# A change to a kernel

A Trainium2 kernel in Tile for eight cores. Each change is traced through the code before it is run; then its result is given, and at the end why.

## The inputs

From the reference program:

~~~python
D_MODEL = 2048
BATCH = 1
SEQ = 256
DEPTH = 1
GRID_W = 64
CTX_LEN = 256
EPS = 1e-6
POOL_GROUPS = 4
POOL_WINDOWS = (2, 4, 8, 16)
POOL_W = D_MODEL // 2
POOL_GC = POOL_W // POOL_GROUPS
POOL_OUT = D_MODEL // POOL_GROUPS
FOUR_GROUPS = 4
FOUR_W = D_MODEL // 2
FOUR_GC = FOUR_W // FOUR_GROUPS
D_SSD = D_MODEL
HEAD_DIM = 64
SSD_HEADS = D_SSD // HEAD_DIM
SSD_GROUPS = 4
HEADS_PER_GROUP = SSD_HEADS // SSD_GROUPS
D_STATE = 128
CONV_W = 5
CHUNK = 128
D_FF = ((8 * D_MODEL // 3 + 255) // 256) * 256
XBC = D_SSD + 2 * SSD_GROUPS * D_STATE
SSD_IN = XBC + 2 * SSD_HEADS
Z_OFF = SSD_IN
POOL_OFF = Z_OFF + D_SSD
FOUR_OFF = POOL_OFF + POOL_W
GATE_OFF = FOUR_OFF + FOUR_W
N_IN = GATE_OFF + 3 * D_MODEL
kernel_name = "hybrid_pool_fourier_ssd_prefix_dit"
_drawn_inputs = setup_float32
def setup_float32(seed: int = 0) -> dict:
    key = jax.random.key(0)
    ks = jax.random.split(key, 26)
    f32 = jnp.float32
    nrm = lambda k, shape, s: jax.random.normal(k, shape, f32) * s
    dt0 = jnp.exp(jax.random.uniform(ks[12], (DEPTH, 2, SSD_HEADS), f32, math.log(1e-3), math.log(1e-1)))
    return {
        "x": nrm(ks[0], (BATCH, SEQ, D_MODEL), 1.0),
        "c": nrm(ks[1], (BATCH, D_MODEL), 1.0),
        "ctx": nrm(ks[2], (BATCH, CTX_LEN, D_MODEL), 1.0),
        "c_ctx": nrm(ks[3], (D_MODEL,), 1.0),
        "w_ada": nrm(ks[4], (DEPTH, D_MODEL, 6 * D_MODEL), 0.5 * D_MODEL ** -0.5),
        "b_ada": nrm(ks[5], (DEPTH, 6 * D_MODEL), 0.01),
        "norm_mix_w": 1.0 + nrm(ks[6], (DEPTH, D_MODEL), 0.05),
        "norm_ffn_w": 1.0 + nrm(ks[7], (DEPTH, D_MODEL), 0.05),
        "w_in": nrm(ks[8], (DEPTH, D_MODEL, N_IN), D_MODEL ** -0.5),
        "conv_w": nrm(ks[9], (DEPTH, CONV_W, XBC), CONV_W ** -0.5),
        "conv_b": nrm(ks[10], (DEPTH, XBC), 0.01),
        "a_log": jnp.log(jax.random.uniform(ks[11], (DEPTH, 2, SSD_HEADS), f32, 1.0, 16.0)),
        "dt_bias": dt0 + jnp.log(-jnp.expm1(-dt0)),
        "d_skip": 1.0 + nrm(ks[13], (DEPTH, SSD_HEADS), 0.1),
        "ssd_norm_w": 1.0 + nrm(ks[14], (DEPTH, D_SSD), 0.05),
        "w_ssd_out": nrm(ks[15], (DEPTH, D_SSD, D_MODEL), D_SSD ** -0.5),
        "w_pool": nrm(ks[16], (DEPTH, POOL_GROUPS, POOL_GC, POOL_OUT), POOL_GC ** -0.5),
        "pool_scale": 1.0 + nrm(ks[17], (DEPTH, D_MODEL), 0.05),
        "w_fourier": nrm(ks[18], (DEPTH, FOUR_W, D_MODEL), FOUR_W ** -0.5),
        "w_out": nrm(ks[19], (DEPTH, D_MODEL, D_MODEL), D_MODEL ** -0.5),
        "w_ffn_gate": nrm(ks[20], (DEPTH, D_MODEL, D_FF), D_MODEL ** -0.5),
        "w_ffn_up": nrm(ks[21], (DEPTH, D_MODEL, D_FF), D_MODEL ** -0.5),
        "w_ffn_down": nrm(ks[22], (DEPTH, D_FF, D_MODEL), D_FF ** -0.5),
        "final_norm_w": 1.0 + nrm(ks[23], (D_MODEL,), 0.05),
    }
def setup_float32(seed=0):
    import zlib
    import numpy as np
    out = dict(_drawn_inputs(seed))
    spreads = {}
    factors = {'ctx': 5.477,
     'c_ctx': 5.234,
     'b_ada': 4.558,
     'norm_mix_w': 3.438,
     'norm_ffn_w': 3.723,
     'conv_b': 59.61,
     'd_skip': 200.0,
     'ssd_norm_w': 23.834,
     'pool_scale': 6.794}
    for name, (base, spread) in spreads.items():
        noise = np.random.default_rng([zlib.crc32(name.encode()), seed]).standard_normal(out[name].shape)
        drawn = base * np.exp(spread * noise) if base else spread * noise
        out[name] = __import__('jax').numpy.asarray(drawn.astype(out[name].dtype))
    for name, factor in factors.items():
        out[name] = (out[name] * factor).astype(out[name].dtype)
    return out
def setup_inputs():
    return {k: jnp.asarray(v).astype(jnp.bfloat16) for k, v in setup_float32(0).items()}
~~~

## The kernel

This version passes the check below. Parts that the changes do not touch are left out, as marked.

~~~python
import numpy as np
import ml_dtypes
from concourse import mybir
import concourse.bass as bass
BF = mybir.dt.bfloat16
F32 = mybir.dt.float32
ACT = mybir.ActivationFunctionType
ALU = mybir.AluOpType
ET = mybir.EngineType
RG = [list(range(8))]
EPS = 1e-6
CORE = ("core_a", "core_b", "hbm")
def input_shard_spec():
    return {
        "w_ssd_out": (None, None, CORE),
        "w_fourier": (None, None, CORE),
        "w_out": (None, None, CORE),
        "w_ffn_gate": (None, None, CORE),
        "w_ffn_up": (None, None, CORE),
        "w_ffn_down": (None, CORE, None),
    }
def _box(n, w):
    i = np.arange(n)
    lo = np.clip(i - w // 2, 0, n)
    hi = np.clip(i + (w - w // 2), 0, n)
    m = np.zeros((n, n))
    for r in range(n):
        m[r, lo[r]:hi[r]] = 1.0 / (hi[r] - lo[r])
    return m
def _constants():
    b16 = ml_dtypes.bfloat16
    t = np.arange(128)
    U = (t[:, None] <= t[None, :]).astype(np.float32)
    L = (t[:, None] >= t[None, :]).astype(np.float32)
    tri = np.concatenate([U, np.ones((128, 128), np.float32), L], axis=1).astype(b16)
    a = 2 * np.pi * np.outer(np.arange(256), np.arange(256)) / 256
    C, S = np.cos(a) / 16, np.sin(a) / 16
    kc = np.zeros((8, 128, 2, 512), b16)
    cc = np.zeros((8, 128, 2, 512), b16)
    for r in range(8):
        if r % 2 == 0:
            k1, k2, c1, c2 = C, S, C, -S
        else:
            w = (2, 4, 8, 16)[r // 2]
            k1 = (np.kron(_box(4, w), _box(64, w)) - np.eye(256)).T
            k2, c1, c2 = np.zeros((256, 256)), np.eye(256), np.zeros((256, 256))
        kc[r] = np.concatenate([k1, k2], axis=1).reshape(2, 128, 512).transpose(1, 0, 2)
        cc[r] = np.concatenate([c1, c2], axis=1).reshape(2, 128, 512).transpose(1, 0, 2)
    selc = np.zeros((128, 8), np.float32)
    for h in range(4):
        selc[[h, 32 + h], h] = 1
        selc[[64 + h, 96 + h], 4 + h] = 1
    return tri, np.eye(128).astype(b16), kc, cc, selc.astype(b16)
def bc(ap, axis, shape):
    return ap.unsqueeze(axis).to_broadcast(shape)
def kernel(tc, ins, outs):
    nc = tc.nc
    PE, V, A, G = nc.tensor, nc.vector, nc.scalar, nc.gpsimd
    out = outs[0]
    tri_c, id_c, kc_c, cc_c, selc_c = [nc.inline_tensor(c, name=n) for c, n in zip(_constants(), ("k_tri", "k_id", "k_kc", "k_cc", "k_selc"))]
    pid = nc.sync.partition_id()
    pidA = nc.scalar.partition_id()
    grp = pid // 2
    grpP = nc.tensor.partition_id() // 2
    loads = []
    held = []
    sizes = []
    def after(later, earlier, why):
        tc.add_manual_dep(later.ins, earlier.ins.name, mybir.DependencyInfo(mybir.DependencyClass.Sync, mybir.DependencyReason.DATA), reason=why)
    def load(o, i):
        ins_ = nc.sync.dma_start(out=o, in_=i)
        size = int(np.prod(o.shape)) * 2
        sizes.append(size)
        total = 0
        for n in range(len(loads) - 1, -1, -1):
            total += sizes[n]
            if total + size > 1700000:
                after(ins_, loads[n], "few loads in flight")
                break
        while held:
            after(ins_, held.pop(), "exchange first")
        loads.append(ins_)
        return ins_
    with tc.tile_pool(name="big", bufs=1) as big, tc.tile_pool(name="sm", bufs=1) as sm, \
            tc.tile_pool(name="ps", bufs=8, space=bass.MemoryType.PSUM) as pp, \
            tc.manual_schedule(engines={ET.PE, ET.SP, ET.DVE, ET.Activation, ET.Pool}):
        def B(name, shape, off, dt=BF):
            return big.tile(shape, dt, name=name, offset=off)
        def T(name, shape, dt=BF, tag=None):
            return sm.tile(shape, dt, name=name, tag=tag or name)
        def PS(name, shape, dt=F32):
            return pp.tile(shape, dt, name=name, tag="bank")
        def mm(o, l, r, start=False, stop=False):
            return PE.matmul(o, l, r, start=start, stop=stop, skip_group_check=True)
        w1 = B("w1", [128, 16, 512], 0)
        wz = B("wz", [128, 16, 256], 16384)
        wpf = B("wpf", [128, 16, 256], 24576)
        adaS = [32768, 40960, 49152, 73728]
        wssd = B("wssd", [128, 16, 256], 81920)
        wfour = B("wfour", [128, 8, 256], 90112)
        wpool = B("wpool", [128, 2, 256], 94208)
        wout = B("wout", [128, 16, 256], 99328)
        xraw = B("xraw", [128, 2, 2048], 107520)
        craw = B("craw", [128, 2, 2048], 115712)
        xnT = B("xnT", [128, 16, 512], 123904)
        ada1 = B("ada1", [128, 16, 512], 140288)
        rows = T("rows", [48, 128])
        rowsA = T("rowsA", [16, 128])
        V.memset(rows[:], 0.0)
        cv = T("cv", [128, 2, 16])
        nc.scalar.dma_start(out=cv[:, 0, :], in_=ins["c"][0].rearrange("(p k) -> p k", p=128))
        nc.scalar.dma_start(out=cv[:, 1, :], in_=ins["c_ctx"].rearrange("(p k) -> p k", p=128))
        ident = T("ident", [128, 128])
        nc.scalar.dma_start(out=ident[:], in_=id_c[:])
        ones_c = T("ones_c", [128, 1])
        V.memset(ones_c[:], 1.0)
        warm = T("warm", [128, 1])
        A.activation(warm[:], ones_c[:], ACT.Silu)
        bada = ins["b_ada"][0].rearrange("(c n) -> c n", c=6)
        for j in range(2):
            nc.scalar.dma_start(out=rowsA[6 * j:6 * j + 6, :], in_=bada[:, bass.ds(pidA * 256 + j * 128, 128)])
        nc.scalar.dma_start(out=rowsA[12:14, :], in_=ins["norm_mix_w"][0][bass.ds(pidA * 256, 256)].rearrange("(j p) -> j p", p=128))
        nc.scalar.dma_start(out=rowsA[14:16, :], in_=ins["norm_ffn_w"][0][bass.ds(pidA * 256, 256)].rearrange("(j p) -> j p", p=128))
        small = []
        def ld(out, in_):
            small.append((out, in_))
        def rowld(r0, vec, off, n):
            ld(rows[r0:r0 + n, :], vec[bass.ds(off, n * 128)].rearrange("(j p) -> j p", p=128))
        brow = T("brow", [1, 288])
        V.memset(brow[0:1, 16:32], 0.0)
        cbrow = T("cbrow", [1, 384])
        for ct in range(4):
            off = pid * 256 + ct * 128 if ct < 2 else 2048 + (ct - 2) * 512 + grp * 128
            ld(rows[16 + 5 * ct:21 + 5 * ct, :], ins["conv_w"][0][:, bass.ds(off, 128)])
            if ct >= 2:
                rowld(36 + ct, ins["conv_b"][0], off, 1)
        ld(cbrow[0:1, 0:256], ins["conv_b"][0][bass.ds(pid * 256, 256)].unsqueeze(0))
        ld(cbrow[0:1, 256:384], ins["conv_b"][0][bass.ds(2048 + grp * 128, 128)].unsqueeze(0))
        for i, n in enumerate(("dt_bias", "a_log")):
            ld(brow[0:1, 8 * i:8 * i + 8], ins[n][0][:, bass.ds(pid * 4, 4)].unsqueeze(0))
        ld(brow[0:1, 16:20], ins["d_skip"][0][bass.ds(pid * 4, 4)].unsqueeze(0))
        ld(brow[0:1, 32:288], ins["final_norm_w"][bass.ds(pid * 256, 256)].unsqueeze(0))
        rows2 = T("rows2", [4, 128])
        ld(rows2[0:2, :], ins["ssd_norm_w"][0][bass.ds(pid * 256, 256)].rearrange("(j p) -> j p", p=128))
        ld(rows2[2:4, :], ins["pool_scale"][0][bass.ds(pid * 256, 256)].rearrange("(j p) -> j p", p=128))
        selc = T("selc", [128, 8])
        ld(selc[:], selc_c[:])
        trib = T("trib", [128, 384])
        ld(trib[:], tri_c[:])
        tri = T("tri", [128, 384], F32)
        kc = T("kc", [128, 2, 512], tag="cs4")
        cc_ = T("cc", [128, 2, 512], tag="cc")
        def load2(o, i, n=2):
            load(o, i)
            for _ in range(n):
                if small:
                    a, b = small.pop(0)
                    nc.sync.dma_start(out=a, in_=b)
        kp = lambda ap: ap.rearrange("(k p) n -> p k n", p=128)
        pk = lambda ap: ap.rearrange("(p k) n -> p k n", p=128)
        win = kp(ins["w_in"][0])
        wada = pk(ins["w_ada"][0])
        for tt in range(2):
            load(xraw[:, tt, :], ins["x"][0][tt * 128:(tt + 1) * 128, :])
        for ch in (1, 0):
            for h in range(2):
                load2(ada1[:, 8 * h:8 * h + 8, ch * 256:(ch + 1) * 256], wada[:, 8 * h:8 * h + 8, bass.ds(ch * 2048 + pid * 256, 256)], 2 * (ch == 0))
        load2(w1[:, 0:8, 0:256], win[:, 0:8, bass.ds(pid * 256, 256)], 3)
        ones_r = T("ones_r", [1, 128])
        V.memset(ones_r[:], 1.0)
        ones_m = T("ones_m", [128, 128])
        V.memset(ones_m[:], 1.0)
        neghalf = T("neghalf", [128, 2], F32)
        G.memset(neghalf[:], -0.5)
        e8 = T("e8", [128, 8], F32)
        G.memset(e8[:], float(np.e))
        class Exchange:
            def __init__(self, *dsts):
                self.cm = tc.collective(replica_groups=RG, shared_outs=list(dsts), sems=len(dsts))
                self.cc = self.cm.__enter__()
                self.n = 0
                self.open = []
            def send(self, dst, src, pattern="R p f -> S p R f", how="repeat"):
                sem = self.cc.sems[self.n]
                self.n += 1
                self.open.append((sem, self.cc.remote_dma_broadcast_einops(dst, src, remote_sem=sem, **{how: pattern}), dst))
            def wait(self, n=1):
                for _ in range(n):
                    sem, inc, dst = self.open.pop(0)
                    self.cc.wait_inc(sem, inc, acquire=[dst])
            def close(self):
                self.cm.__exit__(None, None, None)
        def hilo(dst, src):
            V.tensor_copy(dst[:, 0:2], src)
            return V.tensor_tensor(dst[:, 2:4], src, dst[:, 0:2], ALU.subtract)
        adag = T("adag", [128, 8, 8], F32)
        xa = Exchange(adag[:])
        cs = T("cs", [128, 16, 2])
        ss = T("ss", [128, 4, 2], F32)
        junk = B("junk", [128, 2048], 57344)
        junk2 = B("junk2", [128, 2048], 61440)
        rst = T("rst", [128, 4], F32)
        def sumsq(i, raw, tt):
            V.scalar_tensor_tensor(junk[:, 0:960], raw[:, tt, 0:960], 1.0, raw[:, tt, 0:960], ALU.mult, ALU.mult, accum_out=ss[:, i, 0:1])
            A.activation(junk2[:, 0:1088], raw[:, tt, 960:2048], ACT.Square, accum_out=ss[:, i, 1:2])
        def rnorm(i, raw, tt):
            V.tensor_scalar(rst[:, i:i + 1], ss[:, i, 0:1], ss[:, i, 1:2], 2048 * EPS, ALU.add, ALU.add)
            G.tensor_tensor(rst[:, i:i + 1], rst[:, i:i + 1], neghalf[:, 0:1], ALU.pow)
            V.tensor_scalar(raw[:, tt, :], raw[:, tt, :], rst[:, i:i + 1], float(np.sqrt(2048.0)), ALU.mult, ALU.mult)
        def xpose(raw, c0):
            for k2 in range(8):
                tp = PS("tp", [128, 2, 256], BF)
                for kk in range(2):
                    for tt in range(2):
                        k = 2 * k2 + kk
                        PE.transpose(tp[:, kk, tt * 128:(tt + 1) * 128], raw[:, tt, k * 128:(k + 1) * 128], ident[:])
                dst = xnT[:, 2 * k2:2 * k2 + 2, c0:c0 + 256]
                if k2 in (1, 4, 6):
                    A.copy(dst, tp[:])
                else:
                    last = V.tensor_copy(dst, tp[:])
            return last
        sumsq(0, xraw, 0)
        rnorm(0, xraw, 0)
        sumsq(1, xraw, 1)
        A.activation(cs[:].rearrange("p k v -> p v k"), cv[:], ACT.Silu)
        colpA = PS("colpA", [128, 16], BF)
        PE.transpose(colpA[:], rowsA[:], ident[0:16, 0:16])
        colsA = T("colsA", [128, 16], F32)
        V.tensor_copy(colsA[:], colpA[:])
        bada_col = lambda ch: colsA[:, 0:12].rearrange("p (j c) -> p c j", c=6)[:, ch, :]
        rnorm(1, xraw, 1)
        adav = T("adav", [128, 2, 4], F32)
        sc_t = T("sc_t", [128, 2, 2], F32)
        for ch in (1, 0):
            ap1 = PS("ap1", [128, 2, 2])
            for j in range(2):
                for k in range(16):
                    mm(ap1[:, j, :], ada1[:, k, ch * 256 + j * 128:ch * 256 + (j + 1) * 128], cs[:, k, :], start=(j == 0 and k == 0), stop=(k == 15))
            for j in range(2):
                if ch == 1:
                    V.tensor_scalar(sc_t[:, j, :], ap1[:, j, :], bada_col(1)[:, j:j + 1], 1.0, ALU.add, ALU.add)
                    V.tensor_scalar(adav[:, j, 0::2], sc_t[:, j, :], colsA[:, 12 + j:13 + j], None, ALU.mult)
                else:
                    adone = V.tensor_scalar(adav[:, j, 1::2], ap1[:, j, :], bada_col(0)[:, j:j + 1], None, ALU.add)
            if ch == 1:
                xpose(xraw, 0)
        xa.send(adag[:], adav[:].rearrange("p j v -> p (j v)"))
        xa.wait()
        xa.close()
        adat = lambda k, v: adag[:, k // 2, 4 * (k % 2) + v:4 * (k % 2) + v + 1]
        load2(w1[:, 8:16, 0:256], win[:, 8:16, bass.ds(pid * 256, 256)], 3)
        held[:] = [adone]
        for tt in range(2):
            load2(craw[:, tt, :], ins["ctx"][0][tt * 128:(tt + 1) * 128, :])
        load2(w1[:, :, 256:384], win[:, :, bass.ds(grp * 128 + 2048, 128)], 9)
        wdt = T("wdt", [128, 16, 8])
        for d in range(2):
            load2(wdt[:, :, 4 * d:4 * d + 4], win[:, :, bass.ds(pid * 4 + 3072 + 32 * d, 4)], 4)
        load2(w1[:, :, 384:512], win[:, :, bass.ds(grp * 128 + 2560, 128)])
        for h in range(2):
            load(wz[:, 8 * h:8 * h + 8, :], win[:, 8 * h:8 * h + 8, bass.ds(pid * 256 + 3136, 256)])
        for h in range(2):
            load(wpf[:, 8 * h:8 * h + 8, :], win[:, 8 * h:8 * h + 8, bass.ds(grp * 256 - (pid % 2) * 1024 + 6208, 256)])
        hT = B("hT", [128, 16, 512], 140288)
        def modulate(c0, v, plan):
            for k in range(16):
                o, i, a, b = hT[:, k, c0:c0 + 256], xnT[:, k, c0:c0 + 256], adat(k, v), adat(k, v + 1)
                e = plan[k % len(plan)]
                if e == "A":
                    A.activation(o, i, ACT.Identity, scale=a, bias=b)
                else:
                    {"V": V, "G": G}[e].tensor_scalar(o, i, a, b, ALU.mult, ALU.add)
        modulate(0, 0, "VVG")
        uT = T("uT", [128, 4, 260])
        uTc = T("uTc", [128, 3, 260])
        for u in (uT, uTc):
            G.memset(u[:, :, 0:2], 0.0)
            G.memset(u[:, :, 258:260], 0.0)
        def proj(uo, c0, cts):
            n = len(cts)
            p_ = PS("pj", [128, 2, 256])
            for k in range(16):
                for i, ct in enumerate(cts):
                    mm(p_[:, i, :], w1[:, k, ct * 128:(ct + 1) * 128], hT[:, k, c0:c0 + 256], start=(i == 0 and k == 0), stop=(k == 15))
            A.copy(uo[:, cts[0]:cts[0] + n, 2:258], p_[:, 0:n, :])
        dtp = PS("dtp", [128, 4, 8])
        def dtproj(tts):
            for tt in tts:
                for k in range(16):
                    mm(dtp[:, tt, :], hT[:, k, tt * 128:(tt + 1) * 128], wdt[:, k, :], start=(tt == 0 and k == 0), stop=(k == 15))
        colp = PS("colp", [128, 48], BF)
        PE.transpose(colp[:], rows[:], ident[0:48, 0:48])
        cols = T("cols", [128, 48], F32)
        V.tensor_copy(cols[:], colp[:])
        diag = T("diag", [128, 15, 128], tag="dg")
        def mkdiag(a, b):
            for i in range(a, b):
                V.tensor_scalar(diag[:, i, :], ident[:], cols[:, 16 + i:17 + i], None, ALU.mult)
        mkdiag(0, 10)
        sumsq(2, craw, 0)
        sumsq(3, craw, 1)
        rnorm(2, craw, 0)
        rnorm(3, craw, 1)
        proj(uT, 0, [0, 1])
        def conv_t(uo, dst):
            p_ = PS("cvp", [128, 2, 256])
            for tt in range(2):
                mm(p_[:, tt, :], ones_r[:], cbrow[0:1, 0:256], start=(tt == 0))
            for tt in range(2):
                for ct in range(2):
                    for tap in range(5):
                        mm(p_[:, tt, ct * 128:(ct + 1) * 128], uo[:, ct, tap + tt * 128:tap + tt * 128 + 128], diag[:, 5 * ct + tap, :], stop=(ct == 1 and tap == 4))
            A.activation(dst[:], p_[:], ACT.Silu)
        xs = T("xs", [128, 2, 256], tag="xs")
        xc = T("xc", [128, 2, 256], tag="xc")
        conv_t(uT, xs)
        proj(uT, 0, [2])
        xpose(craw, 256)
        modulate(256, 2, "VAVVG")
        load(kc[:], kc_c[bass.ds(pid, 1)].rearrange("o p a b -> p (o a) b"))
        load(cc_[:], cc_c[bass.ds(pid, 1)].rearrange("o p a b -> p (o a) b"))
        wgs = []
        ada2 = []
        def load_wg(i):
            wgs.append(B("wg%d" % i, [128, 16, 256], 57344 + 8192 * i))
            for h in range(2):
                load(wgs[i][:, 8 * h:8 * h + 8, :], win[:, 8 * h:8 * h + 8, bass.ds(pid * 256 + 7232 + 2048 * i, 256)])
        def load_ada2(i):
            t_ = B("ada2_%d" % i, [128, 16, 256], adaS[i])
            ada2.append(t_)
            for h in range(2):
                load(t_[:, 8 * h:8 * h + 8, :], wada[:, 8 * h:8 * h + 8, bass.ds((3, 4, 2, 5)[i] * 2048 + pid * 256, 256)])
        load_wg(0)
        load_wg(1)
        load_ada2(0)
        load_ada2(1)
        load_wg(2)
        load(wpool[:], ins["w_pool"][0][bass.ds(grp, 1), :, bass.ds((pid % 2) * 256, 256)].rearrange("o (c p) e -> p (o c) e", p=128))
        load(wfour[:], kp(ins["w_fourier"][0]))
        for h in range(2):
            load(wssd[:, 8 * h:8 * h + 8, :], kp(ins["w_ssd_out"][0])[:, 8 * h:8 * h + 8, :])
        load_ada2(2)
        for h in range(2):
            load(wout[:, 8 * h:8 * h + 8, :], kp(ins["w_out"][0])[:, 8 * h:8 * h + 8, :])
        xown = T("xown", [128, 2, 256])
        load(xown[:], ins["x"][0].rearrange("(a p) d -> p a d", p=128)[:, :, bass.ds(pid * 256, 256)])
        bcp = PS("bcp", [128, 288])
        mm(bcp[:], ones_r[:], brow[:], start=True, stop=True)
        brd = T("brd", [128, 288], F32)
        V.tensor_copy(brd[:, 0:20], bcp[:, 0:20])
        A.copy(brd[:, 32:288], bcp[:, 32:288])
        nega = T("nega", [128, 8], F32)
        G.tensor_tensor(nega[:], e8[:], brd[:, 8:16], ALU.pow)
        sel = B("sel", [128, 8, 128], 123904)
        G.tensor_copy(sel[:], bc(selc[:], 2, [128, 8, 128]))
        G.tensor_copy(tri[:], trib[:])
        mkdiag(10, 15)
        def conv_col(e, ct, acc):
            w = lambda tap: cols[:, 16 + 5 * ct + tap:17 + 5 * ct + tap]
            e.tensor_scalar(acc[:], uT[:, ct, 0:256], w(0), 0.0, ALU.mult, ALU.add)
            for tap in range(1, 5):
                src = uT[:, ct, tap:tap + 256]
                if e is V:
                    V.scalar_tensor_tensor(acc[:], src, w(tap), acc[:], ALU.mult, ALU.add)
                else:
                    G.tensor_scalar(gtmp[:], src, w(tap), 0.0, ALU.mult, ALU.add)
                    G.tensor_tensor(acc[:], acc[:], gtmp[:], ALU.add)
        gtmp = T("gtmp", [128, 256], F32)
        accB = T("accB", [128, 256], F32)
        accC = T("accC", [128, 256], F32)
        conv_col(G, 2, accB)
        proj(uTc, 256, [0, 1])
        dtproj((0, 1, 2, 3))
        dtv = T("dtv", [128, 4, 8], F32)
        tmp8 = T("tmp8", [128, 4, 8], F32)
        V.tensor_tensor(dtv[:], dtp[:], bc(brd[:, 0:8], 1, [128, 4, 8]), ALU.add)
        V.scalar_tensor_tensor(tmp8[:], dtv[:], -1.0, dtv[:], ALU.mult, ALU.min)
        A.activation(tmp8[:], tmp8[:], ACT.Exp)
        A.activation(tmp8[:], tmp8[:], ACT.Ln, bias=1.0)
        V.scalar_tensor_tensor(dtv[:], dtv[:], 0.0, tmp8[:], ALU.max, ALU.add)
        da2 = T("da2", [128, 2, 128], F32)
        G.memset(da2[:], 0.0)
        dac = T("dac", [128, 2, 8], F32)
        for tt in range(2):
# ... lines 386 to 388 left out
        V.scalar_tensor_tensor(dac[:], dtv[:, 2:4, :], -1.0, bc(nega[:], 1, [128, 2, 8]), ALU.mult, ALU.mult)
        q4 = lambda t_, st: t_[:, st, :].rearrange("p (h q) -> p h q", q=64)
        xd = [B("xd%d" % d, [128, 2, 256], 134144 + 1024 * d) for d in range(2)]
        xw = [B("xw%d" % d, [128, 2, 256], 136192 + 1024 * d) for d in range(2)]
        xk = B("xk", [128, 2, 256], 138240)
        for st in range(2):
            G.tensor_tensor(q4(xk, st), q4(xs, st), bc(brd[:, 16:20], 2, [128, 4, 64]), ALU.mult)
            for d in range(2):
                G.tensor_tensor(q4(xd[d], st), q4(xs, st), bc(dtv[:, st, 4 * d:4 * d + 4], 2, [128, 4, 64]), ALU.mult)
        proj(uTc, 256, [2])
        proj(uT, 0, [3])
        conv_col(V, 3, accC)
        conv_t(uTc, xc)
        Bc = T("Bc", [128, 2, 128])
        p_ = PS("bct", [128, 2, 128])
        for tt in range(2):
            mm(p_[:, tt, :], ones_r[:], cbrow[0:1, 256:384], start=(tt == 0))
        for tt in range(2):
            for tap in range(5):
                mm(p_[:, tt, :], uTc[:, 2, tap + tt * 128:tap + tt * 128 + 128], diag[:, 10 + tap, :], stop=(tap == 4))
        A.activation(Bc[:], p_[:], ACT.Silu)
        BC = T("BC", [128, 2, 256])
        for i, acc in enumerate((accB, accC)):
            A.activation(BC[:, i, :], acc[:], ACT.Silu, bias=cols[:, 38 + i:39 + i])
        rp = PS("rp", [128, 256])
        mm(rp[0:64, :], da2[:, 0, 0:64], tri[:, 0:256], start=True)
# ... lines 415 to 417 left out
        R = T("R", [128, 256])
# ... lines 419 to 433 left out
        def zproj(j):
            for k in range(16):
                mm(zp[:, j, :], wz[:, k, j * 128:(j + 1) * 128], hT[:, k, 0:256], start=(j == 0 and k == 0), stop=(k == 15))
# ... lines 437 to 495 left out
        zproj(1)
        A.activation(tz[:], zp[:], ACT.Tanh, scale=0.5)
        sz = T("sz", [128, 2, 256], tag="sz")
        V.scalar_tensor_tensor(sz[:], tz[:], 1.0, zp[:], ALU.add, ALU.mult)
        uf = B("uf", [128, 2, 256], 129024)
        p_ = PS("pf", [128, 2, 256])
        for tt in range(2):
            for k in range(16):
                mm(p_[:, tt, :], hT[:, k, tt * 128:(tt + 1) * 128], wpf[:, k, :], start=(tt == 0 and k == 0), stop=(k == 15))
        A.copy(uf[:], p_[:])
        hs = PS("hs", [128, 2, 256])
        for d in range(2):
            for st in range(2):
                mm(hs[:, d, :], Bc[:, st, :], xw[d][:, st, :], start=(d == 0 and st == 0), stop=(st == 1))
        hst = T("hst", [128, 2, 256])
        A.copy(hst[:], hs[:])
        th = T("th", [128, 3, 2, 256])
        def gates(i):
            p_ = PS("gt", [128, 2, 256])
            for j in range(2):
                for k in range(16):
                    mm(p_[:, j, :], wgs[i][:, k, j * 128:(j + 1) * 128], hT[:, k, 0:256], start=(j == 0 and k == 0), stop=(k == 15))
            A.activation(th[:, i], p_[:], ACT.Tanh, scale=0.5)
        gf = B("gf", [128, 2, 512], 132096)
        for ct in range(2):
            p_ = PS("gp", [128, 512])
            for tt in range(2):
                mm(p_[:], uf[:, tt, ct * 128:(ct + 1) * 128], kc[:, tt, :], start=(tt == 0), stop=(tt == 1))
            A.copy(gf[:, ct, :], p_[:])
        gates(0)
        fp = PS("fp", [128, 2, 256])
        for o in range(2):
            for ct in range(2):
                for i in range(2):
                    mm(fp[:, o, :], cc_[:, ct, i * 256 + o * 128:i * 256 + (o + 1) * 128], gf[:, ct, i * 256:(i + 1) * 256], start=(o == 0 and ct == 0 and i == 0), stop=(ct == 1 and i == 1))
        f0 = T("f0", [128, 2, 256])
        A.copy(f0[:], fp[:])
        xb.send(fl(Fg), f0[:].rearrange("p c t -> p (c t)"))
        yp = PS("yp", [128, 2, 256])
        first = True
        for pr in range(2):
            for st in range(2):
                mm(yp[:, pr, st * 128:(st + 1) * 128], xk[:, st, pr * 128:(pr + 1) * 128], ident[:], start=first)
                first = False
        for pr in range(2):
            for i in range(2):
                h = 2 * pr + i
                o = yp[64 * i:64 * i + 64, pr, :]
                hc = slice(h * 64, h * 64 + 64)
                mm(o, xd[0][:, 0, hc], Ef0[:, h, :])
                mm(o[:, 128:256], xd[0][:, 1, hc], Ef1[:, h, :])
                mm(o[:, 0:128], xd[1][:, 0, hc], Eb0[:, h, :])
                mm(o, xd[1][:, 1, hc], Eb1[:, h, :])
                mm(o, hst[:, 0, hc], eA[:, h, :])
                mm(o, hst[:, 1, hc], eA[:, 4 + h, :], stop=True)
        colp2 = PS("colp2", [128, 4], BF)
        PE.transpose(colp2[:], rows2[:], ident[0:4, 0:4])
        cols2 = T("cols2", [128, 4], F32)
        V.tensor_copy(cols2[:], colp2[:])
        yz = T("yz", [128, 2, 256])
        V.tensor_tensor(yz[:], yp[:], sz[:], ALU.mult)
        sq = T("sq", [128, 2, 256])
        V.tensor_tensor(sq[:], yz[:], yz[:], ALU.mult)
        y0 = T("y0", [128, 260])
        y1 = T("y1", [128, 256])
        V.tensor_scalar(y0[:, 0:256], yz[:, 0, :], cols2[:, 0:1], 0.5, ALU.mult, ALU.mult)
        V.tensor_scalar(y1[:], yz[:, 1, :], cols2[:, 1:2], 0.5, ALU.mult, ALU.mult)
        av = T("av", [128, 4, 2], F32)
        def ada_part(i):
            p2 = PS("ap2", [128, 2])
            for j in range(2):
                for k in range(16):
                    mm(p2[:, j:j + 1], ada2[i][:, k, j * 128:(j + 1) * 128], cs[:, k, 0:1], start=(j == 0 and k == 0), stop=(k == 15))
            V.tensor_tensor(av[:, i, :], p2[:], bada_col((3, 4, 2, 5)[i]), ALU.add)
        ada_part(0)
        bfo = T("bfo", [128, 2])
        V.tensor_copy(bfo[:], av[:, 0, :])
        ada_part(1)
        Af = T("Af", [128, 2], F32)
        V.scalar_tensor_tensor(Af[:], av[:, 1, :], 1.0, colsA[:, 14:16], ALU.add, ALU.mult)
        ssp = PS("ssp", [128, 2])
        for tt in range(2):
            for j in range(2):
                mm(ssp[:, tt:tt + 1], sq[:, j, tt * 128:(tt + 1) * 128], ones_c[:], start=(tt == 0 and j == 0), stop=(j == 1))
        ydone = hilo(y0[:, 256:260], ssp[:])
        xb.send(Y0[:], y0[:])
        xb.send(Y1[:], y1[:])
        xb.send(Bg[:], bfo[:])
        xb.wait(3)
        gates(1)
        ppl = PS("ypl", [128, 2, 256])
        for j in range(2):
            for ct in range(2):
                mm(ppl[:, j, :], wpool[:, ct, j * 128:(j + 1) * 128], Fg[:, bass.ds(grpP * 2 + 1, 1), ct, :].rearrange("p o t -> p (o t)"), start=(j == 0 and ct == 0), stop=(ct == 1))
        pfo = PS("yfo", [128, 2, 256])
        for j in range(2):
# ... lines 592 to 594 left out
        V.tensor_reduce(ssg[:], Y0[:, :, 256:260].rearrange("p (g c) (h t) -> p g t c h", c=2, h=2), axis=mybir.AxisListType.XY, op=ALU.add)
        V.tensor_scalar(ssg[:], ssg[:], 0.25 / 512, EPS, ALU.mult, ALU.add)
        G.tensor_tensor(ssg[:].rearrange("p g t -> p (g t)"), ssg[:].rearrange("p g t -> p (g t)"), neghalf[:, 0:1].to_broadcast([128, 8]), ALU.pow)
        xb.wait(1)
        xb.close()
        ypl = T("ypl_s", [128, 2, 256], F32)
        for j in range(2):
            A.activation(ypl[:, j, :], ppl[:, j, :], ACT.Copy, scale=cols2[:, 2 + j:3 + j])
        V.scalar_tensor_tensor(ypl[:], th[:, 0], 1.0, ypl[:], ALU.add, ALU.mult)
        dg8 = T("dg8", [128, 8, 128])
        V.tensor_tensor(dg8[:], bc(ident[:], 1, [128, 8, 128]), bc(ssg[:].rearrange("p g t -> p (g t)"), 2, [128, 8, 128]), ALU.mult)
        yfo = T("yfo_s", [128, 2, 256], F32)
        V.scalar_tensor_tensor(yfo[:], th[:, 1], 1.0, pfo[:], ALU.add, ALU.mult)
# ... lines 608 to 610 left out
        for i in range(2):
            p_ = PS("rbp", [128, 2, 256])
            mm(p_[:].rearrange("p a b -> p (a b)"), ones_m[:], dg8[:, 4 * i:4 * i + 4, :].rearrange("p a b -> p (a b)"), start=True, stop=True)
            A.copy(rb[:, 2 * i:2 * i + 2, :], p_[:])
        yn = B("yn", [128, 8, 2, 256], 132288)
        for g in range(4):
            V.tensor_tensor(yn[:, 2 * g:2 * g + 2, 0, :], Y0[:, 2 * g:2 * g + 2, 0:256], bc(rb[:, g, :], 1, [128, 2, 256]), ALU.mult)
            V.tensor_tensor(yn[:, 2 * g:2 * g + 2, 1, :], Y1[:, 2 * g:2 * g + 2, :], bc(rb[:, g, :], 1, [128, 2, 256]), ALU.mult)
        gus = [B("gu%d" % q, [128, 4, 1408], 11264 * q) for q in range(4)]
        wgt, wup = kp(ins["w_ffn_gate"][0]), kp(ins["w_ffn_up"][0])
        for q in range(4):
            ks = slice(4 * q, 4 * q + 4)
            if q == 1:
                held[:] = [ydone]
            load(gus[q][:, :, 0:704], wgt[:, ks, :])
            load(gus[q][:, :, 704:1408], wup[:, ks, :])
        def gu(k, m):
            w = gus[k // 4][:, k % 4, :]
            if m == 5:
                return gu5[:, k, :]
            return w[:, m * 128:(m + 1) * 128] if m < 5 else w[:, 704 + (m - 6) * 128:704 + (m - 5) * 128]
        C_ = [B("C%d" % j, [128, 8, 256], 115840 + 4096 * j) for j in range(2)]
        D0 = B("D0", [128, 8, 256], 124032)
# ... lines 634 to 638 left out
        for j in range(2):
# ... lines 640 to 643 left out
            xcd.send(C_[j][:], mb[:, j, :])
        xcd.wait(2)
        wdn = B("wdn", [128, 6, 2048], 45056)
        ada_part(2)
# ... lines 648 to 659 left out
        def bias_part(ms):
            for m in ms:
                for k in range(16):
                    mm(bfp[:, m:m + 1], gu(k, m), Bg[:, k // 2, k % 2:k % 2 + 1], start=(m == 0 and k == 0), stop=(k == 15))
# ... lines 664 to 687 left out
        for tt in range(2):
# ... lines 689 to 691 left out
        xcd.send(D1[:], s1[:])
        xcd.wait(2)
        xcd.close()
        for q in range(3, 5):
# ... lines 696 to 703 left out
        def ffn(j, D, rs):
            for m in order:
                a_, b_ = slot[m]
                for r in rs:
                    mm(acc[a_][:, b_, :], gu(2 * r + j, m), D[:, r, 0:256], start=(j == 0 and b_ == 0 and r == 0), stop=(j == 1 and r == 7))
# ... lines 709 to 741 left out
        def down(part, jj, s2, tt, qs, p_, first, nj):
            for i in range(2):
                for j in range(nj):
                    et = 2 * (2 * s2 + i) + (j if nj == 2 else jj)
                    for q in qs:
                        mm(p_[:, i, j, :], wdn[:, q, et * 128:(et + 1) * 128], hid[:, q, tt * 128:(tt + 1) * 128], start=(first and i == 0 and j == 0 and q == qs[0]), stop=(q == 4))
        def evac(n, part, p_, s2):
            (V.tensor_copy if n % 2 == 0 else A.copy)(part[:, 2 * s2:2 * s2 + 2], p_[:])
# ... lines 750 to 767 left out
        def residual(tt):
            ts_ = slice(tt * 128, (tt + 1) * 128)
            xf = PS("xf", [128, 2, 128])
            for j in range(2):
                mm(xf[:, j, :], xhi[:, j, ts_], ident[:], start=(j == 0))
                mm(xf[:, j, :], xlo[:, j, ts_], ident[:])
            return xf
        def add_partials(tt, xf, j):
            for r in range(8):
                mm(xf[:, j, :], E0[:, r, j, :] if tt == 0 else E1[j][:, r, 0, :], dgf[:, j, :], stop=(r == 7))
        def send_rows(tt, xf):
            fo = T("fo%d" % tt, [128, 258])
            ss4 = T("ss4_%d" % tt, [128, 1], F32)
            flat = xf[:].rearrange("p a b -> p (a b)")
            A.activation(sq2[:, 0, :], flat, ACT.Square, accum_out=ss4[:])
            V.tensor_tensor(fo[:, 0:256], flat, brd[:, 32:288], ALU.mult)
            V.tensor_copy(fo[:, 256:257], ss4[:])
            V.tensor_tensor(fo[:, 257:258], ss4[:], fo[:, 256:257], ALU.subtract)
            xe.send(F_s[tt][:], fo[:])
        def reduce_rows(tt, xf):
            for j in range(2):
                add_partials(tt, xf, j)
            send_rows(tt, xf)
        def finish(tt):
            ts_ = slice(tt * 128, (tt + 1) * 128)
            F_ = F_s[tt]
# ... lines 794 to 803 left out
        for jj in range(2):
# ... lines 805 to 809 left out
            if jj == 0:
# ... lines 811 to 814 left out
                xf0 = residual(0)
                xe.wait(1)
                reduce_rows(0, xf0)
                xf1 = residual(1)
        xe.wait(1)
        add_partials(1, xf1, 0)
        xe.wait(2)
        add_partials(1, xf1, 1)
        send_rows(1, xf1)
        finish(0)
        xe.wait(1)
        finish(1)
        xe.close()
~~~

## The check

Each version is built for the chip and then run in the instruction-level simulator with its race detector on. The run must end, and the outputs must be finite and agree with the reference within bounds. A version can fail by a data race, a semaphore race, a deadlock, NaN or inf, wrong values, a read of memory that it has not written, or a refusal by the build. The simulator fills memory that was never written with NaN and refuses most reads of bytes that still belong to an earlier tile. Tile gives a tile its slot at its first write; tiles of one tag take their slots in the order in which the code first writes them, while other ready work may be reordered; a deadlock over slots is found when the kernel is built.

## Change 1, to the kernel above

~~~diff
--- before.py
+++ after.py
@@ -100,12 +100,15 @@
         wfour = B("wfour", [128, 8, 256], 90112)
         wpool = B("wpool", [128, 2, 256], 94208)
         wout = B("wout", [128, 16, 256], 99328)
-        xraw = B("xraw", [128, 2, 2048], 107520)
-        craw = B("craw", [128, 2, 2048], 115712)
-        xnT = B("xnT", [128, 16, 512], 123904)
+        xg = [B("xg%d" % h, [128, 8, 256], 107520 + 4096 * h) for h in range(2)]
+        cg = B("cg", [128, 8, 512], 115712)
+        own = B("own", [64, 2048], 123904)
+        xs_ = [B("xsend%d" % h, [128, 256], 128000 + 512 * h) for h in range(2)]
+        cs_ = B("csend", [128, 512], 129024)
         ada1 = B("ada1", [128, 16, 512], 140288)
         rows = T("rows", [48, 128])
-        rowsA = T("rowsA", [16, 128])
+        rowsA = T("rowsA", [6, 256])
+        rowsN = T("rowsN", [2, 128])
         V.memset(rows[:], 0.0)
         cv = T("cv", [128, 2, 16])
         nc.scalar.dma_start(out=cv[:, 0, :], in_=ins["c"][0].rearrange("(p k) -> p k", p=128))
@@ -117,10 +120,8 @@
         warm = T("warm", [128, 1])
         A.activation(warm[:], ones_c[:], ACT.Silu)
         bada = ins["b_ada"][0].rearrange("(c n) -> c n", c=6)
-        for j in range(2):
-            nc.scalar.dma_start(out=rowsA[6 * j:6 * j + 6, :], in_=bada[:, bass.ds(pidA * 256 + j * 128, 128)])
-        nc.scalar.dma_start(out=rowsA[12:14, :], in_=ins["norm_mix_w"][0][bass.ds(pidA * 256, 256)].rearrange("(j p) -> j p", p=128))
-        nc.scalar.dma_start(out=rowsA[14:16, :], in_=ins["norm_ffn_w"][0][bass.ds(pidA * 256, 256)].rearrange("(j p) -> j p", p=128))
+        nc.scalar.dma_start(out=rowsA[:], in_=bada[:, bass.ds(pidA * 256, 256)])
+        nc.scalar.dma_start(out=rowsN[:], in_=ins["norm_mix_w"][0][bass.ds(pidA * 256, 256)].rearrange("(j p) -> j p", p=128))
         small = []
         def ld(out, in_):
             small.append((out, in_))
@@ -140,8 +141,9 @@
             ld(brow[0:1, 8 * i:8 * i + 8], ins[n][0][:, bass.ds(pid * 4, 4)].unsqueeze(0))
         ld(brow[0:1, 16:20], ins["d_skip"][0][bass.ds(pid * 4, 4)].unsqueeze(0))
         ld(brow[0:1, 32:288], ins["final_norm_w"][bass.ds(pid * 256, 256)].unsqueeze(0))
-        rows2 = T("rows2", [4, 128])
+        rows2 = T("rows2", [6, 128])
         ld(rows2[0:2, :], ins["ssd_norm_w"][0][bass.ds(pid * 256, 256)].rearrange("(j p) -> j p", p=128))
+        ld(rows2[4:6, :], ins["norm_ffn_w"][0][bass.ds(pid * 256, 256)].rearrange("(j p) -> j p", p=128))
         ld(rows2[2:4, :], ins["pool_scale"][0][bass.ds(pid * 256, 256)].rearrange("(j p) -> j p", p=128))
         selc = T("selc", [128, 8])
         ld(selc[:], selc_c[:])
@@ -161,11 +163,11 @@
         win = kp(ins["w_in"][0])
         wada = pk(ins["w_ada"][0])
         for tt in range(2):
-            load(xraw[:, tt, :], ins["x"][0][tt * 128:(tt + 1) * 128, :])
+            load(own[32 * tt:32 * tt + 32, :], ins["x" if tt == 0 else "ctx"][0][bass.ds(pid * 32, 32), :])
         for ch in (1, 0):
             for h in range(2):
                 load2(ada1[:, 8 * h:8 * h + 8, ch * 256:(ch + 1) * 256], wada[:, 8 * h:8 * h + 8, bass.ds(ch * 2048 + pid * 256, 256)], 2 * (ch == 0))
-        load2(w1[:, 0:8, 0:256], win[:, 0:8, bass.ds(pid * 256, 256)], 3)
+        load2(w1[:, 0:8, 0:256], win[:, 0:8, bass.ds(pid * 256, 256)], 4)
         ones_r = T("ones_r", [1, 128])
         V.memset(ones_r[:], 1.0)
         ones_m = T("ones_m", [128, 128])
@@ -194,42 +196,32 @@
             V.tensor_copy(dst[:, 0:2], src)
             return V.tensor_tensor(dst[:, 2:4], src, dst[:, 0:2], ALU.subtract)
         adag = T("adag", [128, 8, 8], F32)
-        xa = Exchange(adag[:])
+        xa = Exchange(xg[0][:], adag[:], xg[1][:], cg[:])
         cs = T("cs", [128, 16, 2])
-        ss = T("ss", [128, 4, 2], F32)
-        junk = B("junk", [128, 2048], 57344)
-        junk2 = B("junk2", [128, 2048], 61440)
-        rst = T("rst", [128, 4], F32)
-        def sumsq(i, raw, tt):
-            V.scalar_tensor_tensor(junk[:, 0:960], raw[:, tt, 0:960], 1.0, raw[:, tt, 0:960], ALU.mult, ALU.mult, accum_out=ss[:, i, 0:1])
-            A.activation(junk2[:, 0:1088], raw[:, tt, 960:2048], ACT.Square, accum_out=ss[:, i, 1:2])
-        def rnorm(i, raw, tt):
-            V.tensor_scalar(rst[:, i:i + 1], ss[:, i, 0:1], ss[:, i, 1:2], 2048 * EPS, ALU.add, ALU.add)
-            G.tensor_tensor(rst[:, i:i + 1], rst[:, i:i + 1], neghalf[:, 0:1], ALU.pow)
-            V.tensor_scalar(raw[:, tt, :], raw[:, tt, :], rst[:, i:i + 1], float(np.sqrt(2048.0)), ALU.mult, ALU.mult)
-        def xpose(raw, c0):
-            for k2 in range(8):
-                tp = PS("tp", [128, 2, 256], BF)
-                for kk in range(2):
-                    for tt in range(2):
-                        k = 2 * k2 + kk
-                        PE.transpose(tp[:, kk, tt * 128:(tt + 1) * 128], raw[:, tt, k * 128:(k + 1) * 128], ident[:])
-                dst = xnT[:, 2 * k2:2 * k2 + 2, c0:c0 + 256]
-                if k2 in (1, 4, 6):
-                    A.copy(dst, tp[:])
-                else:
-                    last = V.tensor_copy(dst, tp[:])
-            return last
-        sumsq(0, xraw, 0)
-        rnorm(0, xraw, 0)
-        sumsq(1, xraw, 1)
+        ss = T("ss", [64, 2], F32)
+        junk = B("junk", [64, 2048], 57344)
+        junk2 = B("junk2", [64, 2048], 61440)
+        rst = T("rst", [64, 1], F32)
+        V.scalar_tensor_tensor(junk[:, 0:960], own[:, 0:960], 1.0, own[:, 0:960], ALU.mult, ALU.mult, accum_out=ss[:, 0:1])
+        A.activation(junk2[:, 0:1088], own[:, 960:2048], ACT.Square, accum_out=ss[:, 1:2])
         A.activation(cs[:].rearrange("p k v -> p v k"), cv[:], ACT.Silu)
-        colpA = PS("colpA", [128, 16], BF)
-        PE.transpose(colpA[:], rowsA[:], ident[0:16, 0:16])
-        colsA = T("colsA", [128, 16], F32)
+        V.tensor_scalar(rst[:], ss[:, 0:1], ss[:, 1:2], 2048 * EPS, ALU.add, ALU.add)
+        G.tensor_tensor(rst[:], rst[:], neghalf[0:64, 0:1], ALU.pow)
+        tp = PS("tp", [128, 16, 64], BF)
+        for h in range(2):
+            V.tensor_scalar(own[:, h * 1024:(h + 1) * 1024], own[:, h * 1024:(h + 1) * 1024], rst[:], float(np.sqrt(2048.0)), ALU.mult, ALU.mult)
+            for k in range(8 * h, 8 * h + 8):
+                PE.transpose(tp[:, k, :], own[:, k * 128:(k + 1) * 128], ident[0:64, 0:64])
+            A.copy(xs_[h][:].rearrange("p (k t) -> p k t", k=8), tp[:, 8 * h:8 * h + 8, 0:32])
+        V.tensor_copy(cs_[:].rearrange("p (k t) -> p k t", k=16), tp[:, :, 32:64])
+        xa.send(xg[0][:], xs_[0][:])
+        colpA = PS("colpA", [128, 14], BF)
+        for j in range(2):
+            PE.transpose(colpA[:, 6 * j:6 * j + 6], rowsA[:, j * 128:(j + 1) * 128], ident[0:6, 0:6])
+        PE.transpose(colpA[:, 12:14], rowsN[:], ident[0:2, 0:2])
+        colsA = T("colsA", [128, 14], F32)
         V.tensor_copy(colsA[:], colpA[:])
         bada_col = lambda ch: colsA[:, 0:12].rearrange("p (j c) -> p c j", c=6)[:, ch, :]
-        rnorm(1, xraw, 1)
         adav = T("adav", [128, 2, 4], F32)
         sc_t = T("sc_t", [128, 2, 2], F32)
         for ch in (1, 0):
@@ -243,16 +235,11 @@
                     V.tensor_scalar(adav[:, j, 0::2], sc_t[:, j, :], colsA[:, 12 + j:13 + j], None, ALU.mult)
                 else:
                     adone = V.tensor_scalar(adav[:, j, 1::2], ap1[:, j, :], bada_col(0)[:, j:j + 1], None, ALU.add)
-            if ch == 1:
-                xpose(xraw, 0)
         xa.send(adag[:], adav[:].rearrange("p j v -> p (j v)"))
-        xa.wait()
-        xa.close()
+        xa.send(xg[1][:], xs_[1][:])
         adat = lambda k, v: adag[:, k // 2, 4 * (k % 2) + v:4 * (k % 2) + v + 1]
-        load2(w1[:, 8:16, 0:256], win[:, 8:16, bass.ds(pid * 256, 256)], 3)
         held[:] = [adone]
-        for tt in range(2):
-            load2(craw[:, tt, :], ins["ctx"][0][tt * 128:(tt + 1) * 128, :])
+        load2(w1[:, 8:16, 0:256], win[:, 8:16, bass.ds(pid * 256, 256)], 4)
         load2(w1[:, :, 256:384], win[:, :, bass.ds(grp * 128 + 2048, 128)], 9)
         wdt = T("wdt", [128, 16, 8])
         for d in range(2):
@@ -260,18 +247,28 @@
         load2(w1[:, :, 384:512], win[:, :, bass.ds(grp * 128 + 2560, 128)])
         for h in range(2):
             load(wz[:, 8 * h:8 * h + 8, :], win[:, 8 * h:8 * h + 8, bass.ds(pid * 256 + 3136, 256)])
+        load(kc[:], kc_c[bass.ds(pid, 1)].rearrange("o p a b -> p (o a) b"))
+        load(cc_[:], cc_c[bass.ds(pid, 1)].rearrange("o p a b -> p (o a) b"))
         for h in range(2):
             load(wpf[:, 8 * h:8 * h + 8, :], win[:, 8 * h:8 * h + 8, bass.ds(grp * 256 - (pid % 2) * 1024 + 6208, 256)])
         hT = B("hT", [128, 16, 512], 140288)
-        def modulate(c0, v, plan):
-            for k in range(16):
-                o, i, a, b = hT[:, k, c0:c0 + 256], xnT[:, k, c0:c0 + 256], adat(k, v), adat(k, v + 1)
+        def modulate(c0, v, src, ks, plan):
+            for k in ks:
+                o, a, b = hT[:, k, c0:c0 + 256].rearrange("p (r t) -> p r t", r=8), adat(k, v), adat(k, v + 1)
                 e = plan[k % len(plan)]
                 if e == "A":
-                    A.activation(o, i, ACT.Identity, scale=a, bias=b)
+                    A.activation(o, src(k), ACT.Identity, scale=a, bias=b)
                 else:
-                    {"V": V, "G": G}[e].tensor_scalar(o, i, a, b, ALU.mult, ALU.add)
-        modulate(0, 0, "VVG")
+                    {"V": V, "G": G}[e].tensor_scalar(o, src(k), a, b, ALU.mult, ALU.add)
+        xsrc = lambda k: xg[k // 8][:, :, (k % 8) * 32:(k % 8) * 32 + 32]
+        csrc = lambda k: cg[:, :, k * 32:k * 32 + 32]
+        xa.wait(2)
+        modulate(0, 0, xsrc, range(8), "VAVG")
+        xa.send(cg[:], cs_[:])
+        xa.wait(1)
+        modulate(0, 0, xsrc, range(8, 16), "VAVG")
+        xa.wait(1)
+        xa.close()
         uT = T("uT", [128, 4, 260])
         uTc = T("uTc", [128, 3, 260])
         for u in (uT, uTc):
@@ -298,11 +295,9 @@
             for i in range(a, b):
                 V.tensor_scalar(diag[:, i, :], ident[:], cols[:, 16 + i:17 + i], None, ALU.mult)
         mkdiag(0, 10)
-        sumsq(2, craw, 0)
-        sumsq(3, craw, 1)
-        rnorm(2, craw, 0)
-        rnorm(3, craw, 1)
         proj(uT, 0, [0, 1])
+        modulate(256, 2, csrc, range(16), "VAVG")
+        proj(uTc, 256, [0, 1])
         def conv_t(uo, dst):
             p_ = PS("cvp", [128, 2, 256])
             for tt in range(2):
@@ -315,11 +310,8 @@
         xs = T("xs", [128, 2, 256], tag="xs")
         xc = T("xc", [128, 2, 256], tag="xc")
         conv_t(uT, xs)
+        dtproj((0, 1, 2, 3))
         proj(uT, 0, [2])
-        xpose(craw, 256)
-        modulate(256, 2, "VAVVG")
-        load(kc[:], kc_c[bass.ds(pid, 1)].rearrange("o p a b -> p (o a) b"))
-        load(cc_[:], cc_c[bass.ds(pid, 1)].rearrange("o p a b -> p (o a) b"))
         wgs = []
         ada2 = []
         def load_wg(i):
@@ -370,8 +362,6 @@
         accB = T("accB", [128, 256], F32)
         accC = T("accC", [128, 256], F32)
         conv_col(G, 2, accB)
-        proj(uTc, 256, [0, 1])
-        dtproj((0, 1, 2, 3))
         dtv = T("dtv", [128, 4, 8], F32)
         tmp8 = T("tmp8", [128, 4, 8], F32)
         V.tensor_tensor(dtv[:], dtp[:], bc(brd[:, 0:8], 1, [128, 4, 8]), ALU.add)
@@ -548,9 +538,9 @@
                 mm(o, xd[1][:, 1, hc], Eb1[:, h, :])
                 mm(o, hst[:, 0, hc], eA[:, h, :])
                 mm(o, hst[:, 1, hc], eA[:, 4 + h, :], stop=True)
-        colp2 = PS("colp2", [128, 4], BF)
-        PE.transpose(colp2[:], rows2[:], ident[0:4, 0:4])
-        cols2 = T("cols2", [128, 4], F32)
+        colp2 = PS("colp2", [128, 6], BF)
+        PE.transpose(colp2[:], rows2[:], ident[0:6, 0:6])
+        cols2 = T("cols2", [128, 6], F32)
         V.tensor_copy(cols2[:], colp2[:])
         yz = T("yz", [128, 2, 256])
         V.tensor_tensor(yz[:], yp[:], sz[:], ALU.mult)
@@ -572,7 +562,7 @@
         V.tensor_copy(bfo[:], av[:, 0, :])
         ada_part(1)
         Af = T("Af", [128, 2], F32)
-        V.scalar_tensor_tensor(Af[:], av[:, 1, :], 1.0, colsA[:, 14:16], ALU.add, ALU.mult)
+        V.scalar_tensor_tensor(Af[:], av[:, 1, :], 1.0, cols2[:, 4:6], ALU.add, ALU.mult)
         ssp = PS("ssp", [128, 2])
         for tt in range(2):
             for j in range(2):
~~~

### Trace

1. The diff, in order.
- Tiles: `xraw`, `craw`, `xnT` go. In come `xg0` at 107520, `xg1` at 111616, `cg` at 115712, `own` [64,2048] at 123904, `xsend0/1` at 128000 and 128512, `csend` at 129024.
- `rowsA` becomes [6,256]; `rowsN` [2,128] is new; `norm_ffn_w` moves to `rows2[4:6]`.
- Each core loads 32 rows of `x` and 32 of `ctx`; the `load2` counts change.
- `xa` has four destinations and semaphores. The norm runs on `own`, and the transposes go into one bank `tp`.
- `colpA`/`colsA` have 14 columns; `colp2`/`cols2` have 6.
- `held` is set before the second half of `w1`; the `kc`/`cc_` loads move earlier.
- `modulate` reads `xg`/`cg`; the waits are split 2, 1, 1.
- `proj(uTc, [0, 1])` and `dtproj` move earlier. `Af` reads `cols2[:, 4:6]`.

2. Bytes of the fixed tiles. `xg0` is 8*256*2 = 4096, ending at 111616; `xg1` ends at 115712; `cg` is 8192, ending at 123904; `own` ends at 128000; `xsend` ends at 129024; `csend` is 1024, ending at 130048. All lie below `ada1` at 140288. No overlap among them, and no earlier tile sits there. The tagged pool grows by about 512 bytes per partition (`rowsA`, `rowsN`); its total cannot be formed with lines left out.

3. Does every row arrive? `small` holds 6 (conv) + 2 (`cbrow`) + 2 + 1 + 1 + 3 (`rows2`) + `selc` + `trib` = 17. Pops: `ada1` with ch=0 gives 2+2 = 4, first `w1` half 4 (8), second half 4 (12), then `w1[:, :, 256:384]` allows 9 and takes the last 5. All 17 are issued before `PE.transpose(colp...)` and `colp2`. `rows2` rows 0-1, 2-3 and 4-5 are all written before the six-row transpose.

4. Columns of `colpA`. `rowsA[:, j*128:...]` is [6,128] and lands in columns 6j..6j+5; `rowsN` lands in 12..13. `bada_col` reads "(j c)" with c=6, so column 6j+c, which matches. `colsA[:, 12 + j]` is still `norm_mix_w`. The former columns 14:16 are read only by `Af` in the printed lines, and that now takes `cols2[:, 4:6]`, written before `ada_part(0)`. Output starts at bytes 0, 12 and 24 with even lengths, so each paired 2-byte transpose word is aligned, the condition the Trainium skill's PSUM page sets for elements to land in place.

5. The norm. `ss[:, 0:1]` comes from V over columns 0:960, `ss[:, 1:2]` from A over 960:2048; together 2048 columns. `rst` is (sum + 2048*EPS)^-0.5, times sqrt(2048), as before. `neghalf[0:64, 0:1]` matches 64 partitions, is memset by G earlier, and G touches no PSUM here.

6. The bank `tp`: 16*64*2 = 2048 bytes, exactly one bank. h=0: transposes k=0..7 of [64,128] against `ident[0:64, 0:64]` give [128,64] each; then `A.copy` reads `tp[:, 0:8, 0:32]`. h=1: PE writes k=8..15 in the same bank. Could PE and ACT collide? The accesses are to one tile, and Tile's tracking serializes two engines on one bank of a tensor. Do the later transposes destroy k=0..7 before `csend` reads `tp[:, :, 32:64]`? A transpose clears the bank's bits and not its data, so the bytes stay. This closes.

7. Layout across the exchange. Core r sends `xsend` as (k t), t=32; "R p f -> S p R f" places it at `xg[h][:, r, :]`. `xsrc(9)` is `xg[1][:, :, 32:64]`, shape [128,8,32]; the output is `hT[:, 9, 0:256]` viewed as r=8, t=32. Token r*32+t is the row loaded with `pid * 32`. `csrc(15)` is `cg[:, :, 480:512]`, inside 512. `adat` is unchanged.

8. Waits. `open` receives xg0, adag, xg1. `xa.wait(2)` pops xg0 and adag; `modulate` over k=0..7 reads only `xg[0]` and `adag`. `send(cg)` appends; `wait(1)` pops xg1 before k=8..15; the final `wait(1)` pops cg before `modulate(256, ...)`. Each destination has its own semaphore, so no wait can be met by another transfer's increments.

9. Can cores wait on each other for ever? Sends xg0, adag and xg1 need local work and none of the other transfers' arrivals. The cg send follows a wait on xg0 and adag, which no core sends after waiting. `xcd` and `xe` also send after a wait. On SP, `adone` holds the second `w1` half; `adone` needs `ada1` (loaded earlier), `cs` and `colsA` (scalar queue), none issued later on SP. No cycle.

10. Removed waits and reuse. `hT` overlays `ada1`: its first write needs `adag`, which follows the `ap1` matmuls, and tile tracking covers the overlap. `sel` at 123904 overlays `own`, last read by PE transposes. `uf` at 129024 overlays `csend`, a source of a remote broadcast. Is the read of `csend` finished? The cg wait counts arrivals here, not departures. The broadcast takes `src` as an operand, so the overlapping tile's release depends on that accessor. What exactly the release waits on is not printed, so this is the remaining risk.

11. PSUM slots and moved work. `dtp` is first written after `cvp`; until `dtv` reads it only `pj` and `bcp` follow. That is far under 8. `proj(uTc, [0, 1])` reads `hT[:, :, 256:512]`, written by the `modulate` just before; `uTc` edges are memset on G earlier. `dtproj` needs `wdt`, loaded earlier. `kc` and `cc_` keep their tags, with no other printed user between the old and new place.

12. Weighing. Every new read has a writer under the right name, shapes agree, and semaphores are separate. The riskiest new access is the write of `uf` over `csend`, closed by tile tracking of the broadcast's source. The forecast is a pass.

Verdict before the run: it passes the check (chance of passing: 80 in 100).

### Result

The version passed the check.

## Why change 1 passed

A near version read memory that it had not written, or went out of bounds:

~~~text
concourse.bass_interp.WorkerFailure: Worker process crashed during simulation: 1 (exit code 1), 2 (exit code 1), 3 (exit code 1), 4 (exit code 1), 5 (exit code 1), 6 (exit code 1), 7 (exit code 1), 8 (exit code 1)
Worker 1 raised ValueError: rowsA_127: access pattern [[256, 6], [1, 256]] at element offset 0, with 2-byte elements, spans bytes [0, 512) of each partition, counted from the tensor's first byte there, but the tensor's bytes there are [0, 256). On trn2 a run past the end does not wrap into the next partition: it lands on whatever is allocated after the tensor in the same one. Keep the access inside the tensor, or allocate one tensor that covers the whole range
[cut]
~~~

From that version to this one:

~~~diff
--- before.py
+++ after.py
@@ -108,5 +108,6 @@
         ada1 = B("ada1", [128, 16, 512], 140288)
         rows = T("rows", [48, 128])
-        rowsA = T("rowsA", [14, 128])
+        rowsA = T("rowsA", [6, 256])
+        rowsN = T("rowsN", [2, 128])
         V.memset(rows[:], 0.0)
         cv = T("cv", [128, 2, 16])
@@ -120,6 +121,6 @@
         A.activation(warm[:], ones_c[:], ACT.Silu)
         bada = ins["b_ada"][0].rearrange("(c n) -> c n", c=6)
-        nc.scalar.dma_start(out=rowsA[0:12, :].rearrange("(c j) p -> c j p", j=2), in_=bada[:, bass.ds(pidA * 256, 256)].rearrange("c (j p) -> c j p", p=128))
-        nc.scalar.dma_start(out=rowsA[12:14, :], in_=ins["norm_mix_w"][0][bass.ds(pidA * 256, 256)].rearrange("(j p) -> j p", p=128))
+        nc.scalar.dma_start(out=rowsA[:], in_=bada[:, bass.ds(pidA * 256, 256)])
+        nc.scalar.dma_start(out=rowsN[:], in_=ins["norm_mix_w"][0][bass.ds(pidA * 256, 256)].rearrange("(j p) -> j p", p=128))
         small = []
         def ld(out, in_):
@@ -216,8 +217,10 @@
         xa.send(xg[0][:], xs_[0][:])
         colpA = PS("colpA", [128, 14], BF)
-        PE.transpose(colpA[:], rowsA[:], ident[0:14, 0:14])
+        for j in range(2):
+            PE.transpose(colpA[:, 6 * j:6 * j + 6], rowsA[:, j * 128:(j + 1) * 128], ident[0:6, 0:6])
+        PE.transpose(colpA[:, 12:14], rowsN[:], ident[0:2, 0:2])
         colsA = T("colsA", [128, 14], F32)
         V.tensor_copy(colsA[:], colpA[:])
-        bada_col = lambda ch: colsA[:, 2 * ch:2 * ch + 2]
+        bada_col = lambda ch: colsA[:, 0:12].rearrange("p (j c) -> p c j", c=6)[:, ch, :]
         adav = T("adav", [128, 2, 4], F32)
         sc_t = T("sc_t", [128, 2, 2], F32)
~~~

The place that could most easily have broken is the regrouped `b_ada` load. It must put six chunks of 256 values where PE can turn them into columns.

The near version kept `rowsA` as [14, 128] and wrote through `rowsA[0:12, :].rearrange("(c j) p -> c j p", j=2)`, so dim j stepped whole partitions. Its run stopped on `[[256, 6], [1, 256]]`: dims j and p fold into one run of 256 elements, 512 bytes in each of six partitions, in a tensor holding 256 bytes there.

The rule stands in the message and in the Trainium skill's DMA page. An SBUF operand's partitions come from dim 0, and a run past a row's end lands on whatever follows in that partition.

Here `rowsA = T("rowsA", [6, 256])` makes each row 512 bytes. `nc.scalar.dma_start(out=rowsA[:], in_=bada[:, bass.ds(pidA * 256, 256)])` then fills it with partition c in dim 0 and both halves inside the row.

The split into j moves to PE: `rowsA[:, j * 128:(j + 1) * 128]` goes to `colpA[:, 6 * j:6 * j + 6]`, and `rowsN` goes to columns 12:14. `bada_col`, with "p (j c) -> p c j", reads column 6j + c, which matches.

The exchange keeps one semaphore per destination, sent in the order of the `Exchange` arguments: xg0, adag, xg1, cg.

On a chip. No chip run of this version is shown, and a pass in the simulator leaves that open.

The trace in hindsight. The forecast was right. Steps 4 and 8 hold: the columns 6j + c and the four separate semaphores are correct on recount. They do not separate this version from the near one, whose columns also matched their readers.

Step 9's "The cg send follows a wait on xg0 and adag" holds, but through `modulate`: `wait_inc` executes nothing by default and the send reads `csend`, yet `manual_schedule` keeps the send on Pool behind G's instructions of the first `modulate`, which read `xg[0]` and `adag`. The no-cycle conclusion stands.

Step 6 tests PE against ACT only. `A.copy` of `xs_[1]` and `V.tensor_copy` of `cs_` also read one bank; Tile's same-bank ordering covers that pair too.

The `rowsA` load's access pattern, where the near version failed, was never tested; only its columns were. Step 12 named `uf` over `csend` as the riskiest access instead, and called closed what step 10 had left as a remaining risk.

The `uf` over `csend` doubt in step 10 rested on an assumed release rule; the pass settles it for the simulator only. The pool total in step 2 rested on left-out lines; the build settles it.

To carry over. When a change regroups a small load into an SBUF tile, check that the destination takes its partitions from dim 0 alone and that each row's run fits the tile's bytes per partition. Then recompute the column index its readers use.
